# A change to a kernel

A Trainium2 kernel in raw Bass. Each change is traced through the code before it is run; then its result is given, and at the end why.

## The inputs

From the reference program:

~~~python
D_MODEL = 1024
BATCH = 1
SEQ = 2048
DEPTH = 1
DEC_BATCH = 1
DEC_SEQ = 64
PAST_LEN = 128
CHUNK = 64
ATTN_HEADS = 4
ATTN_HEAD_DIM = D_MODEL // 16
D_ATTN_QK = ATTN_HEADS * 2 * ATTN_HEAD_DIM
D_ATTN = ATTN_HEADS * 2 * ATTN_HEAD_DIM
REC_HEADS = 4
REC_KEY_DIM = D_MODEL // 8
REC_VAL_DIM = D_MODEL // 8
D_REC_K = REC_HEADS * REC_KEY_DIM
D_REC = REC_HEADS * REC_VAL_DIM
D_MIX = D_ATTN + D_REC
SPLIT_SIZES = (D_ATTN_QK, D_ATTN_QK, D_ATTN, D_ATTN, D_REC_K, D_REC_K, D_REC, D_REC)
PROJ_WIDTH = 2 * D_ATTN_QK + 2 * D_ATTN + 2 * D_REC_K + 2 * D_REC
Q_BLOCK = 128
EPS = 1e-6
ATTN_SCALE = ATTN_HEAD_DIM ** -0.5
kernel_name = 'hybrid_diffattn_hgrn2_streaming'
_drawn_inputs = setup_inputs
def setup_inputs(seed: int = 0) -> dict:
    key = jax.random.key(seed)
    ks = jax.random.split(key, 13)
    nrm = jax.random.normal
    f32 = jnp.float32
    return {
        'x_prompt': nrm(ks[0], (BATCH, SEQ, D_MODEL), f32),
        'x_sample': nrm(ks[1], (DEC_BATCH, DEC_SEQ, D_MODEL), f32),
        'cache_k': nrm(ks[2], (DEPTH, DEC_BATCH, PAST_LEN, ATTN_HEADS, 2 * ATTN_HEAD_DIM), f32),
        'cache_v': nrm(ks[3], (DEPTH, DEC_BATCH, PAST_LEN, ATTN_HEADS, 2 * ATTN_HEAD_DIM), f32),
        'state_h': 0.5 * nrm(ks[4], (DEPTH, DEC_BATCH, REC_HEADS, REC_KEY_DIM, REC_VAL_DIM), f32),
        'norm_g': 1.0 + 0.02 * nrm(ks[5], (DEPTH, D_MODEL), f32),
        'w_in': nrm(ks[6], (DEPTH, D_MODEL, PROJ_WIDTH), f32) * D_MODEL ** -0.5,
        'lambda_qk': 0.1 * nrm(ks[7], (DEPTH, 4, ATTN_HEAD_DIM), f32),
        'subln_g': 1.0 + 0.02 * nrm(ks[8], (DEPTH, 2 * ATTN_HEAD_DIM), f32),
        'rec_lb': 0.1 * nrm(ks[9], (DEPTH + 1, D_REC_K), f32),
        'rec_norm_g': 1.0 + 0.02 * nrm(ks[10], (DEPTH, REC_VAL_DIM), f32),
        'w_out': nrm(ks[11], (DEPTH, D_MIX, D_MODEL), f32) * D_MIX ** -0.5,
        'final_g': 1.0 + 0.02 * nrm(ks[12], (D_MODEL,), f32),
    }
def setup_inputs(seed=0):
    import zlib
    import numpy as np
    out = dict(_drawn_inputs(seed))
    spreads = {}
    factors = {}
    for name, (base, spread) in spreads.items():
        noise = np.random.default_rng([zlib.crc32(name.encode()), seed]).standard_normal(out[name].shape)
        drawn = base * np.exp(spread * noise) if base else spread * noise
        out[name] = jnp.asarray(drawn.astype(out[name].dtype))
    for name, factor in factors.items():
        out[name] = (out[name] * factor).astype(out[name].dtype)
    return out
~~~

## The kernel

This version passes the check below. Parts that the changes do not touch are left out, as marked.

~~~python
from contextlib import ExitStack
import numpy as np
import concourse.bass as bass
from concourse import mybir
P = 128
D_MODEL = 1024
SEQ = 2048
DEC = 64
PAST = 128
HEADS = 4
HD = 64
VD = 128
CHUNK = 64
KT = D_MODEL // P
PT = SEQ // P
NT = PT + 1
SAMPLE = NT - 1
SLOTS = NT + 1
CACHE_SLOT = PT
# ... lines 20 to 23 left out
HP = P // 2
LEVEL_COLS = P + HP * len(HALVES)
EPS = 1e-6
SCALE = HD ** -0.5
# ... lines 28 to 30 left out
def slot_of(t):
    return t if t < PT else CACHE_SLOT + 1
def keys_of(t):
    if t < PT:
        return 0, P * (t + 1)
    return CACHE_SLOT * P, PAST + DEC
def chunks_of(t):
    k0, n = keys_of(t)
    return [(k0 + c, min(512, n - c), c) for c in range(0, n, 512)]
def blocks_of(t, c):
    k0, w, _ = chunks_of(t)[c]
# ... lines 42 to 58 left out
NCH = sum(len(chunks_of(t)) for t in range(NT))
# ... lines 60 to 66 left out
def build(nc, x_turned, norm_turned, x_prompt, x_sample, cache_k, cache_v, state_h, w_in, lambda_qk, subln_g, rec_lb,
# ... lines 68 to 70 left out
    ALU, ACT, AX = mybir.AluOpType, mybir.ActivationFunctionType, mybir.AxisListType
    ctx = ExitStack()
    with ctx:
        def sb(name, shape, dt=f32):
            return ctx.enter_context(nc.sbuf_tensor(name, shape, dt))
        def ps(name):
            return ctx.enter_context(nc.psum_tensor(name, [P, 2, 512], f32))
        xs = nc.dram_tensor("xs", [NT, P, 2 * KT * P], f32).ap()
        mix = nc.dram_tensor("mix", [NT, P, 2, HEADS, VD], f32).ap()
        w_hi = sb("w_hi", [P, KT, 1024], f32r)
        w_lo = sb("w_lo", [P, KT, 1024], f32r)
        w_raw = sb("w_raw", [P, 8, 1024])
        xr = sb("xr", [P, XRING, 2, KT, P], f32r)
        kp = sb("kp", [P, 2, SLOTS * P], f32r)
        vv = sb("vv", [P, SLOTS, VD])
# ... lines 86 to 92 stand in the diff
        ez = sb("ez", [P, 2, P])
        gate = sb("gate", [P, 3, 2, P])
        fb = sb("fb", [P, 3, P])
        rc = sb("rc", [P, 3, P])
        nb = sb("nb", [P, P])
        vr = sb("vr", [P, 3, P])
        lf = sb("lf", [P, P])
        qt = sb("qt", [P, P])
        kt_ = sb("kt_", [P, P])
        dd = sb("dd", [P, NX, P])
        xx = sb("xx", [P, NX, P])
        total = sb("total", [P, 3])
        kq = sb("kq", [P, 2, NS, P])
        kl = kq[:, 0]
        ql = kq[:, 1].rearrange("p l c -> p (l c)")
# ... lines 108 to 113 left out
        mx = sb("mx", [P, 2, 2, P])
        junk = sb("junk", [P, 2 * P])
        junk_rows = (bias[:, D_MODEL:2 * D_MODEL],
                     dd[:, 0:8, :].rearrange("p a c -> p (a c)"))
        x_raw = (w_raw[:, 4, :], w_raw[:, 5, :])
        x_rows = (w_raw[:, 6, :], w_raw[:, 7, :])
        w_raw0 = ([scores[:, m, 1024 * a:1024 * a + 1024] for m in range(2) for a in range(2)]
                  + [vv[:, 8 * a:8 * a + 8, :].rearrange("p k c -> p (k c)") for a in range(2)]
                  + [bias[:, 1024 * a:1024 * a + 1024] for a in range(2)])
        w_halves = w_raw[:, :, :].rearrange("p s (a c) -> p (s a) c", a=2)
        def raw_piece(weights, b, kt):
            first = isinstance(weights, int) and weights == 0
            return w_raw0[kt][:, 512 * b:512 * b + 512] if first else w_halves[:, KT * (1 - b) + kt, :]
        gains = bias[:, 0:D_MODEL]
# ... lines 128 to 134 stand in the diff
        tables = (at[:, :, :].rearrange("p a c -> p (a c)").bitcast(i32), scores[:, 1, 1024:2048].bitcast(i32))
        lamv = masked[:, 0:2 * P].rearrange("p (a d) -> p a d", a=4)
        lbr = sb("lbr", [P, 2, HEADS])
        lbw = sb("lbw", [P, 4, HEADS])
        lb = sb("lb", [P, HEADS])
        oml = sb("oml", [P, HEADS])
        lbh = sb("lbh", [P, 2])
        lam = sb("lam", [P, 6])
        half = sb("half", [P, 2])
        ssq = sb("ssq", [P, 2])
        ms = sb("ms", [P, 2])
        rs = sb("rs", [P, 2])
        gn = sb("gn", [P, KT])
        xsq = sb("xsq", [P, NT])
        xms = sb("xms", [P, NT])
        xrs = sb("xrs", [P, NT])
        nrs = sb("nrs", [P, NT])
        tsq = sb("tsq", [P, 2])
        tms = sb("tms", [P, 2])
        trs = sb("trs", [P, 2])
        rsa = sb("rsa", [P, 1])
        mxs = sb("mxs", [P, 2, 4])
        nmx = sb("nmx", [P, 2])
        sums = sb("sums", [P, 2])
        rsum = sb("rsum", [P, 2])
        cneg = sb("cneg", [P, 1])
        pab = ps("pab")
        qkb = ps("qkb")
        tb = ps("tb")
# ... lines 164 to 176 stand in the diff
        PRIMED_BY = dict(gpsimd=("gates", "k_out0", "k_out1", "v_out", "mix_out0", "mix_out1", "h_out",
                                 "y_out0", "y_out1"),
                         vector=("a_evac", "pb_free", "fin_done", "qk_free", "fo_add"),
                         scalar=("t_evac",), tensor=("fo_mm",))
        assert sorted(PRIME) == sorted(sum(PRIMED_BY.values(), ()))
        S = {name: ctx.enter_context(nc.semaphore(name)) for name in list(PER) + [
            "w_lo_vec", "w_lo_pool", "w_scaled", "x_in0", "x_in1", "gains_in", "const_in", *(f"raw_in{b}{kt}" for b in range(2) for kt in range(KT)), "xs_out0",
            "xs_out1", "xs_out2", "xr_in0", "xr_in1", "xr_in2", "y_out0", "y_out1", "mixin0", "mixin1",
            "rowsin0", "rowsin1",
            "xt_in0", "xt_in1", "x_sq", "x_rs", "x_hi", "x_lo", "fo_rs_mean",
            "masks_ready", "table_ready", "lam_dots", "lb_shifted", "setup_exp", "vec_setup", "pool_setup",
            "apart", "f0_t", "f0_hi", "f0_lo", "fo_t", "fo_hi", "fo_lo", "fo_mm", "fo_add", "fo_sq", "fo_rs", "fo_y"]}
        def need(eng, h, name, n):
            eng.wait_ge(S[name], h * PER[name] + (PRIME.get(name, 0) + n))
# ... lines 191 to 198 left out
        t_use, qk_use, qk_index, at_index = {}, {}, {}, {}
        for t in range(NT):
            t_use["rec", t] = len(t_use)
            if t > 0:
                for c in range(len(chunks_of(t - 1))):
                    t_use["at", t - 1, c] = len(t_use)
            t_use["qk", t] = len(t_use)
            if t == SAMPLE:
                t_use["cache", t] = len(t_use)
            for c in range(len(chunks_of(t))):
# ... lines 209 to 214 left out
        assert len(t_use) == T_USES - 1 and len(qk_use) == QK_USES and T_USES % 2 == 0 and QK_USES % 2 == 0
        def rec_use(h, t):
            return -1 if t == 0 and not (isinstance(h, int) and h == 0) else t_use["rec", t]
        def at_use(h, t, c):
            if t < SAMPLE:
                return t_use["at", t, c]
# ... lines 221 to 227 left out
        def _(sp):
            def raw_load(weights, b, kt):
                place = raw_piece(weights, b, kt)
                if weights is None:
                    sp.dma_start(place, w_out[0, kt * P:(kt + 1) * P, 512 * b:512 * b + 512]
                                 ).then_inc(S[f"raw_in{b}{kt}"], 16)
                else:
                    rows = w_in[0, kt * P:(kt + 1) * P, :].rearrange("p (g h c) -> p g h c", g=8, h=HEADS)
                    sp.dma_start(place.rearrange("p (g c) -> p g c", g=4),
                                 rows[:, 4 * b:4 * b + 4, bass.ds(weights, 1), :].rearrange("p g o c -> p g (o c)")
# ... lines 238 to 267 left out
            with nc.allow_non_contiguous_dma(reason="small constants"):
                sp.dma_start(lamv[:, :, :].rearrange("p a d -> p (a d)"),
                             lambda_qk.rearrange("l a d -> l (a d)").to_broadcast([P, 4 * HD])
                             ).then_inc(S["const_in"], 16)
                sp.dma_start(gains2[:, 0, :], subln_g[0:1, :].to_broadcast([P, VD])).then_inc(S["const_in"], 16)
                sp.dma_start(gains2[:, 1, :], rec_norm_g[0:1, :].to_broadcast([P, VD])).then_inc(S["const_in"], 16)
# ... lines 274 to 276 left out
            def mix_store(h, t):
# ... lines 278 to 281 left out
                if t == PT - 1:
                    sp.dma_start(new_h_prompt[0, 0, bass.ds(h, 1)].rearrange("o d v -> (o d) v"), state[:, :]
                                 ).then_inc(S["h_out"], 16)
            def sample_store(h):
                mix_store(h, SAMPLE)
                sp.dma_start(new_h_sample[0, 0, bass.ds(h, 1)].rearrange("o d v -> (o d) v"), state_s[:, :]
                             ).then_inc(S["hs_out"], 16)
# ... lines 289 to 295 left out
            def head(h, last):
                def one_head(ap):
                    return ap[:, bass.ds(h, 1), :].rearrange("t o d -> t (o d)")
                first = isinstance(h, int) and h == 0
                following = None if last else h + 1
# ... lines 301 to 313 left out
                for t in range(NT):
# ... lines 315 to 317 left out
                            turned_load(t + 2)
                        if t == 0:
                            xs_store(0)
                        if t < NT - 1:
                            xs_store(t + 1)
                    elif 1 <= t and t + 2 < NT:
                        need(sp, h, "proj_done", t)
                        apart(sp)
                        x_load(t + 2)
                    if t == 3:
                        if first:
                            need(sp, h, "proj_done", 1)
                        else:
                            need(sp, h - 1, "pv_done", NT)
                            apart(sp)
# ... lines 333 to 342 stand in the diff
                    if t == 2:
                        for kt in range(KT):
                            raw_ahead(1, kt)
                    if t == (SAMPLE - 1 if first else 5):
                        if first:
                            sp.wait_ge(S["x_lo"], NT)
                            sp.wait_ge(S["x_sq"], NT)
                        for kt in range(KT):
                            raw_ahead(0, kt)
                    if not last and t >= NT - 2:
                        ahead_load(h, t, 2 if t == NT - 2 else 0)
                    if t == SAMPLE and last:
                        need(sp, h, "proj_done", SAMPLE)
                        need(sp, h, "mix_out0", 16 * (EVEN - 1))
# ... lines 357 to 363 left out
                    sp.dma_start(one_head(ko[0, 0, r0:r0 + n]), kn[0:n, t % 2, :]).then_inc(S[f"k_out{t % 2}"], 16)
                    sp.dma_start(one_head(vo[0, 0, r0:r0 + n]), vv[0:n, slot_of(t), :]).then_inc(S["v_out"], 16)
                    if t == SAMPLE:
                        if not last:
# ... lines 368 to 389 left out
            sp.dma_start(gains[:, :], final_g.rearrange("(o d) -> o d", o=1).to_broadcast([P, D_MODEL])
# ... lines 391 to 414 left out
            apart(sp)
            need(sp, HEADS - 1, "k_out1", 16 * ODD)
            apart(sp)
            need(sp, HEADS - 1, "v_out", 16 * NT)
            apart(sp)
            need(sp, HEADS - 1, "h_out", 16)
            apart(sp)
            sp.wait_ge(S["hs_out"], 16 * HEADS)
            apart(sp)
        @block.tensor
        def _(pe):
            mm, tr = nc.tensor.matmul, nc.tensor.transpose
            pe.wait_ge(S["masks_ready"], 1)
            prime(pe, "tensor")
# ... lines 429 to 435 stand in the diff
                    pe.wait_ge(S["x_lo"], t + 1)
                else:
                    pe.wait_ge(S[f"xr_in{slot}"], (h - 1) * (16 * XR_PER[slot]) + 16 * (t // XRING + 1))
                steps = [(b, kt) for b in (1, 0) for kt in range(KT)]
                for b, kt in steps:
                    if kt == 0:
                        need(pe, h, ("a_evac", "pb_free")[b], t)
                    if b == 0 and kt == 6:
                        transpose_recurrence(h, t, first)
                    if b == 0 and kt == 4 and t == SAMPLE and h == HEADS - 1:
                        first_transposes(0)
                    if b == 0 and kt == 2 and before:
                        rec_scores(*before)
                    if t == 0:
# ... lines 450 to 452 left out
                    for part in range(2):
                        x = xr[:, slot, part, kt, :]
                        for w in ((w_hi, w_lo) if part == 0 else (w_hi,)):
                            last = mm(pab[:, b, :], x, w[:, kt, 512 * b:512 * b + 512],
                                      start=(kt == 0 and part == 0 and w is w_hi),
                                      stop=(kt == KT - 1 and part == 1))
                    if t == SAMPLE and kt < KT - 1:
                        last.then_inc(S["w_freed"], 1)
                    if b == 1 and kt >= 1:
                        for c, m in units[max(kt - after, 0):max(kt - after + 1, 0)]:
                            qk(*before, c, m)
                    if b == 0 and kt == 0:
                        for c, m in units[KT - after:]:
                            qk(*before, c, m)
                    if kt == KT - 1:
                        last.then_inc(S[("proj_done", "proj_b")[b]], 1)
            def rec_scores(h, t):
# ... lines 470 to 472 left out
                for part, levels in enumerate(((0, 1), (2, 3, 4))):
                    u = qk_use["rec", t, part]
                    need(pe, h, "qk_free", u - 1)
                    if part == 0:
                        mm(qkb[:, u % 2, 0:P], kl[:, 1, :], ql[:, 0:P], start=True, stop=True)
                    for i, j in enumerate(levels):
                        c0 = HP * i + (P if part == 0 else 0)
                        late = 2 * P + HP * j
                        last = mm(qkb[:, u % 2, c0:c0 + HP], kl[:, 2 + j, :], ql[:, late:late + HP], start=True, stop=True)
                    last.then_inc(S["kscore_done"], 1)
                need(pe, h, "fin_done", t)
                apart(pe)
                tr(oar[0:n, 1, 256:384], kl[:, 0, 0:n], ident[:, :]).then_inc(S["kd_t"], 1)
            def rec_output(h, t):
                n = P if t < PT else DEC
# ... lines 488 to 494 stand in the diff
                    mm(oar[:, 1, 0:P], ql[:, P:2 * P], s_in[:, :], start=False, stop=True)
                mm(oar[:, 1, P:2 * P], kd[0:n, :], vr[0:n, slot3(t), :], start=True, stop=True
# ... lines 497 to 503 stand in the diff
                chunks = chunks_of(t)
                def transposes(c):
                    u = at_use(h, t, c)
                    need(pe, h, "t_evac", u - 1)
                    apart(pe)
                    need(pe, h, "combined", at_index[t, c] + 1)
                    apart(pe)
                    for b, _, n in blocks_of(t, c):
                        last = tr(tb[0:n, u % 2, b:b + P], scores[:, 0, chunks[c][2] + b:chunks[c][2] + b + n],
                                  ident[:, :])
                    last.then_inc(S["at_t"], 1)
                def values(c):
                    u = at_use(h, t, c)
                    need(pe, h, "t_evac", u + 1)
                    blocks = blocks_of(t, c)
                    for j, (b, slot, n) in enumerate(blocks):
                        last = mm(oar[:, 0, 0:VD], at[0:n, u % 2, b:b + P], vv[0:n, slot, :],
                                  start=(c == 0 and j == 0), stop=(c == len(chunks) - 1 and j == len(blocks) - 1))
                    return last
                transposes(0)
                for c in range(len(chunks)):
# ... lines 525 to 527 left out
                        rec_output(h, t)
                    if c == len(chunks) - 1 and following:
                        transpose_qk(*following)
                    last = values(c)
                    if h == HEADS - 1 and t == SAMPLE - 1 and c == 1:
                        first_transposes(1)
                last.then_inc(S["pv_done"], 1)
            def transpose_recurrence(h, t, first):
                u = rec_use(h, t)
                need(pe, h, "t_evac", u - 1)
                need(pe, h, "pb_free", t + 1)
                tr(tb[:, u % 2, 0:P], nb[:, :], ident[:, :])
                tr(tb[:, u % 2, P:2 * P], rc[:, 1, :], ident[:, :])
                tr(tb[:, u % 2, 2 * P:3 * P], rc[:, 2, :], ident[:, :]).then_inc(S["rect_t"], 1)
            def transpose_qk(h, t):
# ... lines 543 to 562 stand in the diff
                need(pe, h, "qk_free", u - 1)
                for part in range(2):
                    last = mm(qkb[:, u % 2, 0:w], q2[:, m, part, :], kp[:, m, k0:k0 + w],
                              start=(part == 0), stop=(part == 1))
                last.then_inc(S["qk_done"], 1)
            def head(h, first):
                for t in range(NT):
                    project(h, t, first)
                    before = (h, t - 1) if t > 0 else None if first else (h - 1, SAMPLE)
                    if before:
                        attend(*before, first, (h, t))
                    else:
                        transpose_qk(h, t)
            def first_transposes(part):
                if part == 0:
                    pe.wait_ge(S["mixin0"], 16)
                    need(pe, HEADS - 1, "pb_free", NT)
                else:
                    pe.wait_ge(S["f0_lo"], 1)
                for kt in range(4):
                    d = P * (4 * part + kt)
                    last = tr(pab[:, 1, P * kt:P * kt + P], heads_in[:, 0, d:d + P], ident[:, :])
                last.then_inc(S[("f0_t", "fo_t")[part]], 1)
            def first_project():
                pe.wait_ge(S["fo_lo"], 1)
                need(pe, HEADS - 1, "a_evac", NT)
                for b, kt in [(b, kt) for b in (1, 0) for kt in range(KT)]:
# ... lines 590 to 596 left out
                    for part in range(2):
                        for w in ((w_hi, w_lo) if part == 0 else (w_hi,)):
                            last = mm(pab[:, b, :], xr[:, 0, part, kt, :], w[:, kt, 512 * b:512 * b + 512],
# ... lines 600 to 603 left out
                last.then_inc(S["fo_mm"], 1)
            def epi_transposes(i, par):
# ... lines 606 to 608 left out
                for kt in range(KT):
                    last = tr(tb[:, kt // 4, P * (kt % 4):P * (kt % 4) + P],
                              heads_in[:, par, P * kt:P * kt + P], ident[:, :])
                last.then_inc(S["fo_t"], 1)
            def epi_project(i, par):
# ... lines 614 to 616 left out
                for kt in range(KT):
                    for part in range(2):
                        x = xr[:, par, part, kt, :]
                        for w in ((w_hi, w_lo) if part == 0 else (w_hi,)):
                            for b in range(2):
                                last = mm(bank[:, b, :], x, w[:, kt, 512 * b:512 * b + 512],
                                          start=(kt == 0 and part == 0 and w is w_hi),
                                          stop=(kt == KT - 1 and part == 1))
                last.then_inc(S["fo_mm"], 1)
# ... lines 626 to 628 left out
            need(pe, HEADS - 1, "t_evac", T_USES - 1)
            first_project()
            attend(HEADS - 1, SAMPLE, False, None)
            need(pe, HEADS - 1, "t_evac", T_USES)
# ... lines 633 to 642 left out
        def _(act):
            F = nc.scalar.activation
            prime(act, "scalar")
            nc.scalar.preload_act_table_set("natural_log_exp_and_others")
            def x_square(t):
                act.wait_ge(S[f"x_in{t % 2}"], 16 * (t // 2) + 16)
                F(x_rows[t % 2], x_rows[t % 2], ACT.Square, accum_out=xsq[:, t:t + 1]).then_inc(S["x_sq"], 1)
            def x_high(t):
# ... lines 651 to 653 left out
                F(xr[:, t % XRING, 0].rearrange("p k c -> p (k c)"), x_raw[t % 2], ACT.Copy).then_inc(S["x_hi"], 1)
            def split_weights(h, b, pieces):
                first = isinstance(h, int) and h < 0
                for kt in pieces:
# ... lines 658 to 667 left out
                    F(w_hi[:, kt, 512 * b:512 * b + 512], raw_piece(h + 1, b, kt), ACT.Copy, scale=gain
# ... lines 669 to 676 left out
            act.wait_ge(S["lam_dots"], 2)
            F(lam[:, 2:4], lam[:, 0:2], ACT.Exp).then_inc(S["setup_exp"], 1)
            act.wait_ge(S["lb_shifted"], 2)
            F(lbw[:, 2:4, :], lbw[:, 0:2, :], ACT.Exp).then_inc(S["setup_exp"], 1)
            def copy_decayed_keys(h, t):
                n = P if t < PT else DEC
                need(act, h, "kd_t", t + 1)
                F(kd[0:n, :], oar[0:n, 1, 256:384], ACT.Copy).then_inc(S["kd_evac"], 1)
            chain = [0]
            def link(h, ins):
                chain[0] += 1
                ins.then_inc(S["act_chain"], 1)
                need(act, h, "act_chain", chain[0])
            def attention_columns(h, t, weights):
# ... lines 691 to 702 stand in the diff
                weights(1)
                F(zz[:, 0, :], pa[:, 3 * P:4 * P], ACT.Copy, scale=scale)
                F(ez[:, 0, :], pa[:, 3 * P:4 * P], ACT.Exp, scale=nrs[:, t:t + 1]).then_inc(S["a_evac"], 1)
            def recurrence_columns(h, t):
                need(act, h, "proj_b", t + 1)
                if h == 0:
                    act.wait_ge(S["x_rs"], t + 1)
                pb = pab[:, 1, :]
                scale, minus = xrs[:, t:t + 1], nrs[:, t:t + 1]
                F(fb[:, 0:2, :].rearrange("p g c -> p (g c)"), pb[:, 0:2 * P], ACT.Exp, scale=minus)
                link(h, F(fb[:, 2, :], pb[:, P:2 * P], ACT.Exp, scale=scale))
                link(h, F(fb[:, :, :], fb[:, :, :], ACT.Ln, bias=1.0))
                F(rc[:, :, :], fb[:, :, :], ACT.Exp, scale=-1.0)
                F(vr[:, slot3(t), :], pb[:, 2 * P:3 * P], ACT.Copy, scale=scale)
                need(act, h, "gates", t)
                F(zz[:, 1, :], pb[:, 3 * P:4 * P], ACT.Copy, scale=scale)
                F(ez[:, 1, :], pb[:, 3 * P:4 * P], ACT.Exp, scale=minus).then_inc(S["b_evac"], 1)
            def gate_sigmoids(h, t):
                need(act, h, "a_evac", t + 1)
                link(h, F(ez[:, :, :], ez[:, :, :], ACT.Ln, bias=1.0))
                F(ez[:, :, :], ez[:, :, :], ACT.Exp, scale=-1.0).then_inc(S["z_ready"], 1)
            def copy_weights(h, t, chunks):
                for c in chunks:
                    u = at_use(h, t, c)
                    w = P * len(blocks_of(t, c))
                    need(act, h, "at_t", at_index[t, c] + 1)
                    F(at[:, u % 2, 0:w], tb[:, u % 2, 0:w], ACT.Copy).then_inc(S["t_evac"], 1)
            def sum_squares(h, t):
                need(act, h, "rec_out", t + 1)
                need(act, h, "pv_done", t + 1)
                F(junk[:, 0:P], oar[:, 0, 0:P], ACT.Square, scale=rsum[:, 0:1], accum_out=ssq[:, 0:1])
                F(junk[:, P:2 * P], oar[:, 1, 0:P], ACT.Square, accum_out=ssq[:, 1:2]).then_inc(S["sumsq"], 1)
            def copy_recurrence(h, t):
                u = rec_use(h, t)
                need(act, h, "rect_t", t + 1)
# ... lines 738 to 756 stand in the diff
                for m in range(2):
                    last = F(scores[:, m, 0:n], scores[:, m, 0:n], ACT.Exp, bias=nmx[:, m:m + 1], scale=SCALE,
                             accum_out=sums[:, m:m + 1])
                last.then_inc(S["prob_ready"], 1)
            def decay_exp(h, t):
                need(act, h, "dist_ready", t + 1)
                if t > 0 or not (isinstance(h, int) and h == 0):
                    need(act, h, "k_decayed", t)
                    need(act, h, "q_decayed", t)
                F(xx[:, :, :], dd[:, :, :], ACT.Exp).then_inc(S["decay_ready"], 1)
            def head(h, first):
                chain[0] = 0
                for t in range(NT):
                    before = (h, t - 1) if t > 0 else None if first else (h - 1, SAMPLE)
# ... lines 771 to 788 left out
                    chunks = len(chunks_of(before[1])) if before else 0
# ... lines 790 to 808 left out
            def first_hi(part):
                act.wait_ge(S[("f0_t", "fo_t")[part]], 1)
                F(xr[:, 0, 0, 4 * part:4 * part + 4, :].rearrange("p k c -> p (k c)"), pab[:, 1, :], ACT.Copy
                  ).then_inc(S[("f0_hi", "fo_hi")[part]], 1)
            def epi_hi(i, par):
                act.wait_ge(S["fo_t"], 2 * i + (par + 1))
                past(act, "fo_mm", 2 * i + (par - 1))
                F(xr[:, par, 0], tb[:, :, :], ACT.Copy).then_inc(S["fo_hi"], 1)
            def epi_square(i, par):
                past(act, "fo_add", 2 * i + (par + 1))
                F(junk_rows[par], rows_in[:, par, :], ACT.Square,
                  accum_out=tsq[:, par:par + 1]).then_inc(S["fo_sq"], 1)
            assert len(chunks_of(SAMPLE - 1)) == 4 and KT == 8
# ... lines 822 to 839 left out
        def _(dve):
            v = nc.vector
            tt, stt, ts = v.tensor_tensor, v.scalar_tensor_tensor, v.tensor_scalar
            prime(dve, "vector")
            setup = [0]
            def setup_link(ins):
                setup[0] += 1
                ins.then_inc(S["vec_setup"], 1)
                dve.wait_ge(S["vec_setup"], setup[0])
            def x_low(t):
                dve.wait_ge(S["x_hi"], t + 1)
                tt(xr[:, t % XRING, 1].rearrange("p k c -> p (k c)"), x_raw[t % 2],
                   xr[:, t % XRING, 0].rearrange("p k c -> p (k c)").bitcast(f32), ALU.subtract
                   ).then_inc(S["x_lo"], 1)
            def split_weights(h, b, pieces):
                for kt in pieces:
                    need(dve, h + 1, "w_hi_ready", hi_of(b, kt))
                    half_ = slice(512 * b, 512 * b + 512)
                    out, raw, high = w_lo[:, kt, half_], raw_piece(h + 1, b, kt), w_hi[:, kt, half_].bitcast(f32)
                    if h + 1 == 0:
                        low = stt(out, raw, gn[:, kt:kt + 1], high, ALU.mult, ALU.subtract)
# ... lines 861 to 867 stand in the diff
            split_weights(-1, 0, (0, 1, 3, 4, 5, 7))
            x_low(1)
            dve.wait_ge(S["const_in"], 80)
            for j in range(2):
                v.tensor_tensor_reduce(out=nb[:, HD * j:HD * j + HD], in0=lamv[:, 2 * j, :], in1=lamv[:, 2 * j + 1, :], scale=1.0,
                                       scalar=0.0, op0=ALU.mult, op1=ALU.add, accum_out=lam[:, j:j + 1]
                                       ).then_inc(S["lam_dots"], 1)
            setup_link(tt(lb[:, :], lbr[:, 0, :], lbr[:, 1, :], ALU.max))
            for r in range(2):
                tt(lbw[:, r, :], lbr[:, r, :], lb[:, :], ALU.subtract).then_inc(S["lb_shifted"], 1)
            dve.wait_ge(S["setup_exp"], 2)
            setup_link(tt(lam[:, 4:5], lam[:, 3:4], lam[:, 2:3], ALU.subtract))
            setup_link(v.tensor_scalar_add(lam[:, 5:6], lam[:, 4:5], -LAM_INIT))
            setup_link(tt(lb[:, :], lbw[:, 2, :], lbw[:, 3, :], ALU.add))
            setup_link(v.reciprocal(oml[:, :], lb[:, :]))
            setup_link(tt(lb[:, :], lbw[:, 2, :], oml[:, :], ALU.mult))
            setup_link(tt(oml[:, :], lbw[:, 3, :], oml[:, :], ALU.mult))
            setup_link(ts(gains2[:, 0, :], gains2[:, 0, :], 1.0 - LAM_INIT, None, ALU.mult))
# ... lines 886 to 890 left out
            def make_bias():
                dve.wait_ge(S["w_lo_pool"], LO_FIRST["w_lo_pool"])
                for part in range(2):
                    dve.wait_ge(S["table_ready"], part + 1)
                    last = v.tensor_copy(bias[:, 1024 * part:1024 * part + 1024], tables[part])
                setup_link(last)
                setup_link(stt(bias[:, :], bias[:, :], -1.0, bias[:, :], ALU.mult, ALU.min))
                setup_link(v.memset(bias[0:CHUNK, SEQ - CHUNK:SEQ], MASKED))
# ... lines 899 to 903 left out
            def sum_scores(h, t):
                added = 0
                for part, (levels, a, b) in enumerate((((0, 1), 0, P + 2 * HP), ((2, 3, 4), P + 2 * HP, LEVEL_COLS))):
                    u = qk_use["rec", t, part]
                    need(dve, h, "kscore_done", 2 * t + part + 1)
                    tt(masked[:, a:b], qkb[:, u % 2, 0:b - a], causal[:, a:b], ALU.mult).then_inc(S["qk_free"], 1)
                    need(dve, h, "qk_free", u + 1)
                    for j in levels:
                        late = st.rearrange("p (b a r) -> p b a r", a=2, r=HALVES[j])[:, :, 1, :]
                        level = masked[:, P + HP * j:P + HP * j + HP].rearrange("p (b r) -> p b r", r=HALVES[j])
                        if added:
                            need(dve, h, "level_sum", (len(HALVES) - 1) * t + added)
                        summed = tt(late, late, level, ALU.add)
                        added += 1
                        if added < len(HALVES):
# ... lines 919 to 933 stand in the diff
            def recurrence_columns(h, t):
                need(dve, h, "b_evac", t + 1)
                if h == 0:
                    dve.wait_ge(S["x_rs"], t + 1)
                ts(rc[:, 1, :], rc[:, 1, :], FMIN, None, ALU.max)
                stt(nb[:, :], pab[:, 1, 0:P], xrs[:, t:t + 1], rc[:, 0, :], ALU.mult, ALU.mult).then_inc(S["pb_free"], 1)
            def finish(h, t):
                need(dve, h, "rs_ready", t + 1)
                need(dve, h, "gates", t + 1)
                need(dve, h, f"mix_out{t % 2}", 16 * (t // 2))
                a = slot3(t)
                stt(mx[:, t % 2, 0, :], oar[:, 0, 0:P], rsa[:, 0:1], gate[:, a, 0, :], ALU.mult, ALU.mult)
                s = state if t < PT else state_s
                if t == 0:
                    need(dve, h, "h_out", 0)
# ... lines 949 to 953 left out
            def accumulate_decay(h, t):
                need(dve, h, "t_evac", rec_use(h, t) + 1)
                v.tensor_tensor_scan(dd[:, NX - 1, :], ones[:, :], lf[:, :], 0.0, ALU.mult, ALU.add
                                     ).then_inc(S["cum_ready"], 1)
            def biased_scores(h, t, before):
                chunks = chunks_of(t)
# ... lines 960 to 962 left out
                for c, (_, w, off) in enumerate(chunks):
                    for m in range(2):
# ... lines 965 to 969 left out
                        v.tensor_tensor_reduce(
                            out=scores[:, m, off:off + w], in0=qkb[:, u % 2, 0:w],
                            in1=bias[:, zero + off:zero + off + w], scale=1.0,
# ... lines 973 to 985 left out
            def combine(h, t, body):
# ... lines 987 to 989 left out
                for _, w, off in chunks_of(t):
                    stt(scores[:, 0, off:off + w], scores[:, 1, off:off + w], cneg[:, 0:1], scores[:, 0, off:off + w],
                        ALU.mult, ALU.add).then_inc(S["combined"], 1)
            def apply_decay(h, t):
# ... lines 994 to 996 left out
                tt(kl[:, :, :], kt_[:, :].unsqueeze(1).to_broadcast([P, NS, P]), xx[:, 0:NS, :], ALU.mult
# ... lines 998 to 1024 left out
            def first_lo(part):
                dve.wait_ge(S[("f0_hi", "fo_hi")[part]], 1)
                blocks = slice(4 * part, 4 * part + 4)
                tt(xr[:, 0, 1, blocks, :].rearrange("p k c -> p (k c)"), pab[:, 1, :],
                   xr[:, 0, 0, blocks, :].rearrange("p k c -> p (k c)").bitcast(f32), ALU.subtract
                   ).then_inc(S[("f0_lo", "fo_lo")[part]], 1)
            def epi_lo(i, par):
                dve.wait_ge(S["fo_hi"], 2 * i + (par + 1))
                tt(xr[:, par, 1].rearrange("p k c -> p (k c)"), tb[:, :, :].rearrange("p b c -> p (b c)"),
                   xr[:, par, 0].rearrange("p k c -> p (k c)").bitcast(f32), ALU.subtract
                   ).then_inc(S["fo_lo"], 1)
            def epi_add(i, par):
# ... lines 1037 to 1039 left out
                rows = rows_in[:, par, :]
                tt(rows, (pab, qkb)[par][:, :, :].rearrange("p b c -> p (b c)"), rows, ALU.add
# ... lines 1042 to 1072 left out
        def _(pool):
# ... lines 1074 to 1076 left out
            def setup_link(ins):
                setup[0] += 1
                ins.then_inc(S["pool_setup"], 1)
                pool.wait_ge(S["pool_setup"], setup[0])
            g.memset(half[:, :], -0.5)
            g.memset(ident[:, :], 0.0)
            setup_link(g.memset(causal[:, :], 1.0))
            g.affine_select(out=ident[:, :], in_=ident[:, :], compare_op=ALU.not_equal, fill=1.0, base=0,
                            pattern=[[-1, P]], channel_multiplier=1).then_inc(S["masks_ready"], 1)
            def x_scale(t):
                pool.wait_ge(S["x_sq"], t + 1)
                setup_link(g.tensor_scalar(xms[:, t:t + 1], xsq[:, t:t + 1], 1.0 / D_MODEL, EPS, ALU.mult, ALU.add))
                setup_link(g.tensor_tensor(xrs[:, t:t + 1], xms[:, t:t + 1], half[:, 0:1], ALU.pow))
# ... lines 1090 to 1098 left out
            def split_weights(h, b, pieces):
                for kt in pieces:
                    need(pool, h + 1, "w_hi_ready", hi_of(b, kt))
                    half_ = slice(512 * b, 512 * b + 512)
                    out, raw, high = w_lo[:, kt, half_], raw_piece(h + 1, b, kt), w_hi[:, kt, half_].bitcast(f32)
                    if h + 1 == 0:
                        setup_link(g.tensor_scalar(raw, raw, gn[:, kt:kt + 1], None, ALU.mult))
                    g.tensor_tensor(out, raw, high, ALU.subtract).then_inc(S["w_lo_pool"], 1)
# ... lines 1107 to 1123 left out
            setup_link(keep(out, [[-BASE, P // BASE], [0, BASE]], 0, 1))
            setup_link(keep(out, [[BASE, P // BASE], [1, BASE]], 0, -1))
            for j, s in enumerate(HALVES):
                nblk = HP // s
                out = causal[:, P + HP * j:P + HP * j + HP].rearrange("p (b r) -> p b r", b=nblk)
                setup_link(keep(out, [[-2 * s, nblk], [0, s]], 0, 1))
                setup_link(keep(out, [[2 * s, nblk], [0, s]], s - 1, -1))
# ... lines 1131 to 1135 left out
            def gates(h, t):
                need(pool, h, "z_ready", t + 1)
                link(h, g.tensor_tensor(zz[:, :, :], zz[:, :, :], ez[:, :, :], ALU.mult))
                g.tensor_tensor(gate[:, slot3(t), :, :], zz[:, :, :], gains2[:, :, :], ALU.mult).then_inc(S["gates"], 1)
            def apply_decay(h, t):
                need(pool, h, "decay_ready", t + 1)
                g.tensor_tensor(ql[:, 0:2 * P].rearrange("p (l c) -> p l c", l=2),
                                qt[:, :].unsqueeze(1).to_broadcast([P, 2, P]), xx[:, NX - 2:NX, :], ALU.mult)
                for j, s in enumerate(HALVES):
                    late = 2 * P + HP * j
                    halves = [a.rearrange("p (b a r) -> p b a r", a=2, r=s)[:, :, 1, :] for a in (qt[:, :], xx[:, 2 + j, :])]
                    last = g.tensor_tensor(ql[:, late:late + HP].rearrange("p (b r) -> p b r", r=s), *halves, ALU.mult)
                last.then_inc(S["q_decayed"], 1)
# ... lines 1149 to 1154 left out
            def exponents(h, t):
# ... lines 1156 to 1158 left out
                sub = ALU.subtract
                for j, s in enumerate(HALVES):
                    c = cum.rearrange("p (b a r) -> p b a r", a=2, r=s)
                    o = dd[:, 2 + j, :].rearrange("p (b a r) -> p b a r", a=2, r=s)
                    ref = c[:, :, 0, s - 1:s].to_broadcast([P, P // (2 * s), s])
# ... lines 1164 to 1166 left out
                ref = c[:, :, 1:2].to_broadcast([P, P // BASE, BASE])
                g.tensor_tensor(dd[:, 1, :].rearrange("p (b r) -> p b r", r=BASE), ref, c, sub)
                g.tensor_tensor(dd[:, NX - 2, :].rearrange("p (b r) -> p b r", r=BASE), c, ref, sub)
                g.tensor_tensor(dd[:, 0, 0:n], cum[:, n - 1:n].to_broadcast([P, n]), cum[:, 0:n], sub
                                ).then_inc(S["dist_ready"], 1)
            def head(h, first):
                chain[0] = 0 if first else -2
                for t in range(NT):
# ... lines 1175 to 1186 left out
                    gates(h, t)
# ... lines 1188 to 1200 left out
_INS = ["x_turned", "norm_turned", "x_prompt", "x_sample", "cache_k", "cache_v", "state_h", "w_in", "lambda_qk", "subln_g", "rec_lb",
        "rec_norm_g", "w_out", "final_g"]
_OUTS = [(1, SEQ, D_MODEL), (1, DEC, D_MODEL), (1, 1, SEQ, HEADS, 2 * HD), (1, 1, SEQ, HEADS, VD),
         (1, 1, HEADS, VD, VD), (1, 1, DEC, HEADS, 2 * HD), (1, 1, DEC, HEADS, VD), (1, 1, HEADS, VD, VD)]
# ... lines 1205 to 1223 left out
~~~

## The check

Each version is built for the chip and then run in the instruction-level simulator with its race detector on. The run must end, and the outputs must be finite and agree with the reference within bounds. A version can fail by a data race, a semaphore race, a deadlock, NaN or inf, wrong values, a read of memory that it has not written, or a refusal by the build. The simulator fills memory that was never written with NaN and refuses most reads of bytes that still belong to an earlier tile.

## Change 1, to the kernel above

~~~diff
--- before.py
+++ after.py
@@ -86,7 +86,7 @@
         scores = sb("scores", [P, 2, SEQ])
         bias = sb("bias", [P, SEQ])
         at = sb("at", [P, 2, 512])
-        qn = sb("qn", [P, 4, P])
+        qn = sb("qn", [P, P])
         q2 = sb("q2", [P, 2, 2, P], f32r)
         kn = sb("kn", [P, 2, P])
         zz = sb("zz", [P, 2, P])
@@ -128,7 +128,7 @@
         heads_in = xr[:, 2].rearrange("p a k c -> p a (k c)").bitcast(f32)
         rows_in = scores[:, :, SEQ - D_MODEL:SEQ]
         xn = vv[:, 0:2 * KT, :].rearrange("p (a k) c -> p a (k c)", a=2)
-        kc = sb("kc", [P, 2, P])
+        kc = sb("kc", [P, P])
         ident = sb("ident", [P, P])
         ones = sb("ones", [P, P])
         gains2 = sb("gains2", [P, 2, P])
@@ -164,13 +164,13 @@
         oar = ps("oar")
         PER = dict(
             w_hi_ready=2 * KT, w_freed=2 * (KT - 1), proj_b=NT, proj_done=NT, a_evac=NT, b_evac=NT, qk_nat=NT, qk_hi=NT + 1,
-            pb_free=NT, z_ready=NT, gates=NT, rect_t=NT, qk_t=NT + 1,
+            pb_free=NT, z_ready=NT, gates=NT, rect_t=NT, qk_t=NT + 1, q_hi=NT, q_split=NT,
             t_evac=T_USES, qk_done=2 * NCH, kscore_done=2 * NT, qk_free=QK_USES, neg_max=NT, prob_ready=NT,
             combined=NCH, at_t=NCH, pv_done=NT, cum_ready=NT, dist_ready=NT, decay_ready=NT, k_decayed=NT,
             q_decayed=NT, kd_t=NT, kd_evac=NT, rec_acc=NT, level_sum=(len(HALVES) - 1) * NT, rec_out=NT, sumsq=NT, rs_ready=NT, fin_done=NT,
             head_set=1, vec_chain=2 * NT, pool_chain=3 * NT, act_chain=3 * NT,
             k_out0=16 * EVEN, k_out1=16 * ODD, v_out=16 * NT, mix_out0=16 * EVEN, mix_out1=16 * ODD,
-            h_out=16, hs_out=16, cache_in=64)
+            h_out=16, hs_out=16, cache_in=48)
         PRIME = dict(a_evac=1, pb_free=1, fin_done=1, qk_free=2, t_evac=2, gates=1,
                      k_out0=16, k_out1=16, v_out=16, mix_out0=16, mix_out1=16, h_out=16,
                      fo_mm=2, fo_add=2, y_out0=16, y_out1=16)
@@ -333,10 +333,7 @@
                             sp.wait_ge(S["hs_out"], 16 * h)
                             apart(sp)
                             need(sp, h - 1, "qk_t", NT + 1)
-                        for d in range(2):
-                            sp.dma_start(kc[:, :, HD * d:HD * d + HD],
-                                         one_head(cache_k[0, 0]).rearrange("t (m e) -> t m e", m=2)
-                                         ).then_inc(S["cache_in"], 16)
+                        sp.dma_start(kc[:, :], one_head(cache_k[0, 0])).then_inc(S["cache_in"], 16)
                         sp.dma_start(vv[:, CACHE_SLOT, :], one_head(cache_v[0, 0])).then_inc(S["cache_in"], 16)
                         sp.dma_start(state_s[:, :], state_h[0, 0, bass.ds(h, 1)].rearrange("o d v -> (o d) v")
                                      ).then_inc(S["cache_in"], 16)
@@ -429,7 +426,7 @@
             def project(h, t, first):
                 before = (h, t - 1) if t > 0 else None if first else (h - 1, SAMPLE)
                 units = qk_units(before[1]) if before else []
-                after = 2 if t > 0 else 4
+                after = 2 if len(units) > 2 else 4
                 slot = t % XRING
                 if first:
                     pe.wait_ge(S["x_hi"], t + 1)
@@ -488,7 +485,7 @@
                 need(pe, h, "kd_evac", t + 1)
                 need(pe, h, "rec_acc", t + 1)
                 if t == SAMPLE:
-                    need(pe, h, "cache_in", 64)
+                    need(pe, h, "cache_in", 48)
                 s_in = state if t < PT else state_s
                 mm(oar[:, 1, 0:P], st[:, :], vr[:, slot3(t), :], start=True, stop=t == 0)
                 if t > 0:
@@ -497,7 +494,7 @@
                    ).then_inc(S["rec_out"], 1)
             def attend(h, t, first, following):
                 if t == SAMPLE:
-                    need(pe, h, "cache_in", 64)
+                    need(pe, h, "cache_in", 48)
                 need(pe, h, "fin_done", t)
                 if h == HEADS - 1 and t == SAMPLE:
                     pe.wait_ge(S["fo_lo"], 2)
@@ -543,20 +540,19 @@
                 u = t_use["qk", t]
                 need(pe, h, "t_evac", u - 1)
                 need(pe, h, "qk_nat", t + 1)
-                for j in range(4):
-                    last = tr(tb[:, u % 2, P * j:P * j + P], qn[:, j, :], ident[:, :])
-                last.then_inc(S["qk_t"], 1)
+                tr(tb[:, u % 2, 0:P], qn[:, :], ident[:, :])
+                tr(tb[:, u % 2, P:2 * P], kn[:, t % 2, :], ident[:, :]).then_inc(S["qk_t"], 1)
                 if t == SAMPLE:
                     u = t_use["cache", t]
                     need(pe, h, "t_evac", u - 1)
-                    need(pe, h, "cache_in", 64)
-                    for m in range(2):
-                        last = tr(tb[:, u % 2, P * m:P * m + P], kc[:, m, :], ident[:, :])
-                    last.then_inc(S["qk_t"], 1)
+                    need(pe, h, "cache_in", 48)
+                    tr(tb[:, u % 2, 0:P], kc[:, :], ident[:, :]).then_inc(S["qk_t"], 1)
             def qk_units(t):
                 return [(c, m) for c in range(len(chunks_of(t))) for m in range(2)]
             def qk(h, t, c, m):
                 if c == 0:
+                    need(pe, h, "q_split", t + 1)
+                if c == len(chunks_of(t)) - 1:
                     need(pe, h, "t_evac", t_use["cache" if t == SAMPLE else "qk", t] + 1)
                 k0, w, _ = chunks_of(t)[c]
                 u = qk_use["qk", t, c, m]
@@ -691,12 +687,10 @@
                 need(act, h, "proj_done", t + 1)
                 pa = pab[:, 0, :]
                 scale = xrs[:, t:t + 1]
-                F(qn[:, :, :].rearrange("p j (d e) -> p j d e", d=2),
-                  pa[:, 0:2 * P].rearrange("p (j e) -> p j e", j=4).unsqueeze(2).to_broadcast([P, 4, 2, HD]),
-                  ACT.Copy, scale=scale).then_inc(S["qk_nat"], 1)
+                need(act, h, f"k_out{t % 2}", 16 * (t // 2))
+                F(qn[:, :], pa[:, 0:P], ACT.Copy, scale=scale)
+                F(kn[:, t % 2, :], pa[:, P:2 * P], ACT.Copy, scale=scale).then_inc(S["qk_nat"], 1)
                 weights(0)
-                need(act, h, f"k_out{t % 2}", 16 * (t // 2))
-                F(kn[:, t % 2, :], pa[:, P:2 * P], ACT.Copy, scale=scale)
                 if t == 0:
                     need(act, h, "v_out", 0)
                 F(vv[:, slot_of(t), :], pa[:, 2 * P:3 * P], ACT.Copy, scale=scale)
@@ -738,19 +732,23 @@
                 F(lf[:, :], tb[:, u % 2, P:2 * P], ACT.Ln, scale=lbh[:, 1:2], bias=lbh[:, 0:1])
                 F(qt[:, :], tb[:, u % 2, 0:P], ACT.Copy)
                 F(kt_[:, :], tb[:, u % 2, 2 * P:3 * P], ACT.Copy, scale=lbh[:, 1:2]).then_inc(S["t_evac"], 1)
+            def high_keys(u, col, s0):
+                for m in range(2):
+                    rows = slice(HD * m, HD * m + HD)
+                    last = F(kp[rows, m, s0:s0 + P], tb[rows, u % 2, col:col + P], ACT.Copy)
+                last.then_inc(S["qk_hi"], 1)
             def copy_qk(h, t):
                 u = t_use["qk", t]
                 need(act, h, "qk_t", t + 1)
-                F(q2[:, :, 0, :], tb[:, u % 2, 0:2 * P].rearrange("p (m c) -> p m c", m=2), ACT.Copy)
-                s0 = slot_of(t) * P
-                F(kp[:, :, s0:s0 + P], tb[:, u % 2, 2 * P:4 * P].rearrange("p (m c) -> p m c", m=2), ACT.Copy
-                  ).then_inc(S["qk_hi"], 1)
+                for m in range(2):
+                    rows = slice(HD * m, HD * m + HD)
+                    for place in range(2):
+                        last = F(q2[HD * place:HD * place + HD, m, 0, :], tb[rows, u % 2, 0:P], ACT.Copy)
+                last.then_inc(S["q_hi"], 1)
+                high_keys(u, P, slot_of(t) * P)
                 if t == SAMPLE:
-                    u = t_use["cache", t]
                     need(act, h, "qk_t", NT + 1)
-                    s0 = CACHE_SLOT * P
-                    F(kp[:, :, s0:s0 + P], tb[:, u % 2, 0:2 * P].rearrange("p (m c) -> p m c", m=2), ACT.Copy
-                      ).then_inc(S["qk_hi"], 1)
+                    high_keys(t_use["cache", t], 0, CACHE_SLOT * P)
             def softmax_exp(h, t):
                 n = keys_of(t)[1]
                 need(act, h, "neg_max", t + 1)
@@ -861,7 +859,10 @@
                     else:
                         low = tt(out, raw, high, ALU.subtract)
                     low.then_inc(S["w_lo_vec"], 1)
-            v.memset(ones[:, :], 1.0)
+            setup_link(v.memset(ones[:, :], 1.0))
+            for m in range(2):
+                rows = slice(HD - HD * m, P - HD * m)
+                tt(q2[rows, m, 1, :], ones[rows, :], ones[rows, :], ALU.subtract)
             dve.wait_ge(S["gains_in"], 16)
             x_low(0)
             split_weights(-1, 1, (0, 1, 3, 4, 5, 7))
@@ -919,15 +920,20 @@
                             summed.then_inc(S["level_sum"], 1)
                 summed.then_inc(S["rec_acc"], 1)
             def low_keys(u, col, s0):
-                keys = kp[HD:P, :, s0:s0 + P]
-                tt(keys, tb[HD:P, u % 2, col:col + 2 * P].rearrange("p (m c) -> p m c", m=2), keys.bitcast(f32),
-                   ALU.subtract).then_inc(S["t_evac"], 1)
+                for m in range(2):
+                    rows, place = slice(HD * m, HD * m + HD), slice(HD - HD * m, P - HD * m)
+                    last = tt(kp[place, m, s0:s0 + P], tb[rows, u % 2, col:col + P],
+                              kp[rows, m, s0:s0 + P].bitcast(f32), ALU.subtract)
+                last.then_inc(S["t_evac"], 1)
             def split_qk(h, t):
                 u = t_use["qk", t]
+                need(dve, h, "q_hi", t + 1)
+                for m in range(2):
+                    rows = slice(HD * m, HD * m + HD)
+                    last = tt(q2[rows, m, 1, :], tb[rows, u % 2, 0:P], q2[rows, m, 0, :].bitcast(f32), ALU.subtract)
+                last.then_inc(S["q_split"], 1)
                 need(dve, h, "qk_hi", t + 1)
-                tt(q2[:, :, 1, :], tb[:, u % 2, 0:2 * P].rearrange("p (m c) -> p m c", m=2),
-                   q2[:, :, 0, :].bitcast(f32), ALU.subtract)
-                low_keys(u, 2 * P, slot_of(t) * P)
+                low_keys(u, P, slot_of(t) * P)
                 if t == SAMPLE:
                     need(dve, h, "qk_hi", NT + 1)
                     low_keys(t_use["cache", t], 0, CACHE_SLOT * P)
~~~

### Trace

1. The hunks in order.
 - `qn` shrinks to [P, P], 1.5 KiB less per partition.
 - `kc` shrinks to [P, P].
 - `PER` gains `q_hi=NT` and `q_split=NT`, and `cache_in` goes from 64 to 48.
 - SP sends one `kc` DMA instead of two.
 - `after` is chosen by `len(units)`.
 - Two PE waits on `cache_in` become 48.
 - `transpose_qk` does two transposes (`qn`, `kn`) plus one for the cache. `qk` waits on `q_split` at chunk 0 and on `t_evac` at the last chunk.
 - `attention_columns` writes `qn` and `kn` before `qk_nat`, after the `k_out` wait.
 - `copy_qk` and `high_keys` (ACT) read `tb` by 64-row halves, with a new increment `q_hi`.
 - DVE setup links `ones` and writes zeros into half of `q2[.., 1, :]`.
 - `low_keys` and `split_qk` work by halves, and the q part now waits only on `q_hi`.

2. Space and cache counts. SBUF shrinks. The cache DMAs are `kc`, `vv[:, CACHE_SLOT]` and `state_s`, 3 x 16 = 48, which is `PER["cache_in"]` and every printed wait. A head issues them once, at t == 3. Reuse of `kc` still follows `need(sp, h - 1, "qk_t", NT + 1)`. The count closes.

3. Algebra. After the transpose, rows 0-63 of `tb[.., 0:P]` hold q_0 and rows 64-127 hold q_1.
 - `copy_qk` puts high q_m on both row halves of `q2[:, m, 0, :]`.
 - `split_qk` puts low q_m on rows 64m to 64m+63 of `q2[:, m, 1, :]`. The other half is the setup zero: m=0 uses rows 64-127, m=1 rows 0-63.
 - `kp[:, m]` holds high k_m on rows 64m and low k_m on the other half.
 - Part 0 gives qhi·khi + qhi·klo, and part 1 gives qlo·khi + 0·klo. Only qlo·klo is dropped, which is negligible.
 Key columns are P:2P for the tile and 0:P for the cache, matching `high_keys(u, P, ...)` and `low_keys(u, P, ...)`. The values hold.

4. Is the zero half written before use? `setup_link(v.memset(ones...))` waits for the memset, so the subtract reads finished ones. The zero writes precede every `q_split` increment on the strict FIFO DVE queue, and PE waits on `q_split`. No later instruction writes those halves. Both SBUF inputs start on the same row. The helper counts its own increments.

5. Legality. The half-height ACT and DVE accesses start at partitions 0 or 64, span 64 rows, and reach partitions through dim 0. `low_keys` has one PSUM input and one SBUF input on the same start row, with output on the other half. Matmul operands stay f32r. No refusal shows.

6. Reuse of `qn` and `kn`. PE now reads `kn[:, t % 2, :]`, and `qk_nat` follows that write. At t=2, ACT overwrites `kn[:, 0, :]`. PE's transpose of t=0 is finished if ACT has passed `qk_t` 1 in `copy_qk(h, 0)`; its place in ACT's loop is left out, but it must precede the scores of t=0. The SP store is covered by `k_out0` >= 16*1 plus prime and base.

7. Can the earlier `k_out` wait deadlock? At t=2 it needs store 0, at t=16 store 14, and at t=0 of the next head the sample store of the previous one. The printed SP store of (h, 16) comes before the `if t == SAMPLE:` block that follows it, and no printed wait before store t-2 depends on `qk_nat` of t. SP lines between are left out; no cycle appears in print.

8. Loop split by `after`. With 2 units (t=0 to 4, except head 0 at t=0), `after` = 4: kt=4 takes unit 0, kt=5 unit 1, and `units[4:]` is empty. With 8 units and `after` = 2: kt=2..7 take units 0..5, and `units[6:]` takes the last two. Each unit is issued once.

9. Are early chunks safe without `t_evac`? At t=15 chunks 0 to 2 use slots 0-11, whose low keys were covered by earlier last-chunk waits on this in-order PE. Chunk 3 includes slot 15 and waits. At SAMPLE there is one chunk, so both waits occur, with `t_use["cache", t] + 1` covering the cache keys. Overwriting `q2` follows `qk_t`, issued after all earlier `qk` matmuls. This closes.

10. Counts: `q_hi` and `q_split` increment once per t, NT per head. `t_evac` still increments once per `low_keys`, `qk_hi` NT+1 times and `qk_t` NT+1 times. All match `PER`.

11. Is bank `tb[:, u % 2]` used by one engine at a time? Before, `split_qk` began with `need(dve, h, "qk_hi", t + 1)`, so all DVE reads followed the last ACT read. Now ACT issues `last.then_inc(S["q_hi"], 1)` and goes straight to `high_keys(u, P, ...)`, reading `tb[rows, u % 2, P:2P]` twice with no wait. DVE, released by `q_hi`, issues `tt(q2[rows, m, 1, :], tb[rows, u % 2, 0:P], ...)` twice. For t=0, m=0, both read rows 0-63 of one 2 KiB bank: ACT bytes 512-1023, DVE bytes 0-511. `qk_hi` is waited for only afterwards, and ACT has no wait on `q_split`. Nothing orders the two.

12. Do disjoint columns save it? The Trainium skill's page "PSUM — Partial Sum Buffer" says the hazard goes by bank and 32-partition quadrant. It counts a ScalarE read against a VectorE read as a collision even on disjoint columns. With m equal the quadrants are the same; even with m offset, ACT's second read and DVE's second share rows 64-127. The pair repeats for every tile of every head.

13. Does surrounding code keep to this rule? `recurrence_columns` on DVE waits for `b_evac`, set after ACT's last read of `pab` bank 1, although `rc` is ready earlier. `finish` waits for `rs_ready`, whose name places it after ACT's sums. `epi_lo` and `first_lo` wait for ACT's whole copy. The printed ACT and DVE bank sharing is serialized. The SAMPLE cache transpose takes the next `u`, so that overlap uses the other bank.

14. Weighing. Values, counts, chunks, zeros and reuse close. The open item is the unordered ACT and DVE reads of one `tb` bank between `q_hi` and `qk_hi`, present from the first tile. The data stay correct if reads are harmless to the checker, so a pass remains possible. A checker that treats a bank conflict as a race should report it first. The forecast is a PSUM bank conflict.

Verdict before the run: it fails with a data race (chance of passing: 36 in 100).

### Result

The version failed with a data race.

~~~text
PsumBankConflict: PSUM bank conflict (core 0): DVE READ(tb) and the earlier Activation READ(tb) both use PSUM bank 5, partitions 0-31, and nothing orders them: the earlier instruction is Activation instruction #43 and engine DVE is only synchronized with Activation instructions through #42.
Prior Instruction I-10279 : ACT Activation out=[dt.float32r@kp_set:[[4608, 64], [1, 128]]] in=[dt.float32@tb_set+640:[[1024, 64], [1, 128]], 0, 1, 0] func=ActivationFunctionType.Copy 
Current Instruction I-14132 : DVE TensorTensor wait:S[q_hi]>=1 out=[dt.float32r@q2_set+128:[[512, 64], [1, 128]]] in=[dt.float32@tb_set+512:[[1024, 64], [1, 128]], dt.float32@q2_set:[[512, 64], [1, 128]]] op=AluOpType.subtract 
~~~

## Trying a fix

Step 11 found this: the DVE `tt` released by `S[q_hi]>=1` reads `tb_set+512`, while Activation #43, the first `high_keys` read, takes `tb_set+640` in bank 5. Waiting for `qk_hi` before the q subtracts orders both, without making ACT wait for DVE.

~~~diff
--- before.py
+++ after.py
@@ -929,9 +929,9 @@
                 u = t_use["qk", t]
                 need(dve, h, "q_hi", t + 1)
+                need(dve, h, "qk_hi", t + 1)
                 for m in range(2):
                     rows = slice(HD * m, HD * m + HD)
                     last = tt(q2[rows, m, 1, :], tb[rows, u % 2, 0:P], q2[rows, m, 0, :].bitcast(f32), ALU.subtract)
                 last.then_inc(S["q_split"], 1)
-                need(dve, h, "qk_hi", t + 1)
                 low_keys(u, P, slot_of(t) * P)
                 if t == SAMPLE:
~~~

Every DVE read of the bank now follows both `high_keys` reads, and the cache tile lies in the other bank. No count or space changes, and ACT reaches `qk_hi` without needing DVE's q part, so no cycle appears. `q_split` still precedes `low_keys`, so early chunks remain free of `t_evac`. A second fault hidden by the first, likely around the moved `k_out` wait or the half-height layout, is the remaining risk. Chance of passing: 85 in 100.

The patched version passed the check.

The pass confirms that waiting for `qk_hi` before the q subtracts ends the conflict with no second fault in the check; the patched version was not run on a chip. The patch cures the fault. It gives up the overlap of DVE's q subtracts with ACT's key copies, and leaves the `q_hi` wait redundant, since ACT raises `qk_hi` later. The rest of the change stays, including the `q_split` wait.

## Why change 1 failed

The deciding rule is in the message and in the Trainium skill's page "PSUM — Partial Sum Buffer": two engines in one bank and quadrant must be ordered, two reads included. Before the change, `need(dve, h, "qk_hi", t + 1)` stood ahead of both DVE subtractions and so protected them. On a chip (not run), that page reports an error and wrong data when such reads overlap.

The trace in hindsight. The forecast was right. Step 11 decided it, and step 12 applied the bank and quadrant rule. Step 1 is false in "Two PE waits on `cache_in` become 48": three do, in `rec_output`, `attend` and `transpose_qk`. Step 6 rested on ACT's left-out loop and step 7 on left-out SP lines. Step 13 took the order behind `rs_ready` from its name. The result settles step 14's doubt whether the checker objects to two reads. The patched version's pass supports the other closed steps, since it keeps the zero halves, the early `k_out` wait and the `q_split` wait.

To carry over. When a semaphore is split so that a second engine starts earlier, check whether the signalling engine still reads or writes the same PSUM bank and quadrant after the new increment, with nothing else to order the two accesses; disjoint columns and read-only access do not excuse it.
